# A change to a kernel

A Trainium2 kernel in raw Bass. Each change is traced through the code before it is run; then its result is given, and at the end why.

## The inputs

From the reference program:

~~~python
D_MODEL = 1024
BATCH = 1
SEQ = 256
DEPTH = 2
N_META = 16
D_FF = 2816
NORM_EPS = 1e-6
RET_HEADS = 4
RET_DK = 128
RET_DV = 128
RET_CHUNK = 128
GDN_HEADS = 4
GDN_DK = 128
GDN_DV = 128
GDN_CONV = 4
GDN_CHUNK = 64
GDN_QKV = 2 * GDN_HEADS * GDN_DK + GDN_HEADS * GDN_DV
SWA_HEADS = 8
SWA_KV_HEADS = 2
SWA_DH = 64
SWA_WINDOW = 128
SB_HEADS = 8
SB_DH = 64
ATT_BLOCK = 128
AB_WIDTHS = (RET_HEADS * RET_DK, RET_HEADS * RET_DK, RET_HEADS * RET_DV, RET_HEADS * RET_DV,
             GDN_QKV, GDN_HEADS * GDN_DV, GDN_HEADS, GDN_HEADS)
AB_IN = 2 * RET_HEADS * RET_DK + 2 * RET_HEADS * RET_DV + GDN_QKV + GDN_HEADS * GDN_DV + 2 * GDN_HEADS
AB_OUT = RET_HEADS * RET_DV + GDN_HEADS * GDN_DV
CD_WIDTHS = (SWA_HEADS * SWA_DH, SWA_KV_HEADS * SWA_DH, SWA_KV_HEADS * SWA_DH,
             SB_HEADS * SB_DH, SB_HEADS * SB_DH, SB_HEADS * SB_DH)
CD_IN = SWA_HEADS * SWA_DH + 2 * SWA_KV_HEADS * SWA_DH + 3 * SB_HEADS * SB_DH
_drawn_inputs = setup_inputs
def setup_inputs(seed: int = 0) -> dict:
    key = jax.random.key(seed)
    ks = jax.random.split(key, 16)
    f32 = jnp.float32
    n_even = (DEPTH + 1) // 2
    n_odd = DEPTH // 2
    def dense(k, shape, fan_in):
        return jax.random.normal(k, shape, f32) * fan_in ** -0.5
    x = jax.random.normal(ks[0], (BATCH, SEQ, D_MODEL), f32)
    meta_tokens = jax.random.normal(ks[1], (N_META, D_MODEL), f32)
    norm_gains = 1.0 + 0.01 * jax.random.normal(ks[2], (DEPTH, 6, D_MODEL), f32)
    ffn_w_gate = dense(ks[3], (DEPTH, 2, D_MODEL, D_FF), D_MODEL)
    ffn_w_up = dense(ks[4], (DEPTH, 2, D_MODEL, D_FF), D_MODEL)
    ffn_w_down = dense(ks[5], (DEPTH, 2, D_FF, D_MODEL), D_FF)
    ab_w_in = dense(ks[6], (n_even, D_MODEL, AB_IN), D_MODEL)
    ab_conv_w = dense(ks[7], (n_even, GDN_CONV, GDN_QKV), GDN_CONV)
    ab_a_log = jnp.log(jax.random.uniform(ks[8], (n_even, GDN_HEADS), f32, 1.0, 16.0))
    dt = jnp.exp(jax.random.uniform(ks[9], (n_even, GDN_HEADS), f32, math.log(1e-3), math.log(1e-1)))
    ab_dt_bias = dt + jnp.log(-jnp.expm1(-dt))
    ab_out_norm = 1.0 + 0.01 * jax.random.normal(ks[10], (n_even, GDN_DV), f32)
    ab_w_out = dense(ks[11], (n_even, AB_OUT, D_MODEL), AB_OUT)
    cd_w_in = dense(ks[12], (n_odd, D_MODEL, CD_IN), D_MODEL)
    cd_sinks = jax.random.normal(ks[13], (n_odd, SWA_HEADS), f32)
    cd_w_out = dense(ks[14], (n_odd, CD_OUT, D_MODEL), CD_OUT)
    return {"x": x, "meta_tokens": meta_tokens, "norm_gains": norm_gains,
            "ffn_w_gate": ffn_w_gate, "ffn_w_up": ffn_w_up, "ffn_w_down": ffn_w_down,
            "ab_w_in": ab_w_in, "ab_conv_w": ab_conv_w, "ab_a_log": ab_a_log, "ab_dt_bias": ab_dt_bias,
            "ab_out_norm": ab_out_norm, "ab_w_out": ab_w_out,
            "cd_w_in": cd_w_in, "cd_sinks": cd_sinks, "cd_w_out": cd_w_out}
def setup_inputs(seed=0):
    import zlib
    import numpy as np
    out = dict(_drawn_inputs(seed))
    spreads = {}
    factors = {'ab_out_norm': 8.0, 'cd_sinks': 8.0}
    for name, (base, spread) in spreads.items():
        noise = np.random.default_rng([zlib.crc32(name.encode()), seed]).standard_normal(out[name].shape)
        drawn = base * np.exp(spread * noise) if base else spread * noise
        out[name] = __import__('jax').numpy.asarray(drawn.astype(out[name].dtype))
    for name, factor in factors.items():
        out[name] = (out[name] * factor).astype(out[name].dtype)
    return out
~~~

## The kernel

This version passes the check below. Parts that the changes do not touch are left out, as marked.

~~~python
from contextlib import ExitStack
import concourse.bass as bass
from concourse import mybir
import numpy as np
F32 = mybir.dt.float32
F32R = mybir.dt.float32r
ALU = mybir.AluOpType
ACT = mybir.ActivationFunctionType
AX = mybir.AxisListType
P = 128
N_META = 16
SEQ = 256
T = N_META + SEQ
D = 1024
KD = D // P
FF = 2816
KF = FF // P
EPS = 1e-6
CB = 256
RAW = KD * CB
NR = 6
NW = 4
NPAIR = FF // CB
NBLK = D // CB
# ... lines 25 to 30 stand in the diff
EXP_SET = "natural_log_exp_and_others"
SILU_SET = "silu_and_others"
AB_IN = 4104
CD_IN = 2304
AB_CHUNKS = AB_IN // CB
CD_CHUNKS = CD_IN // CB
SUBLAYERS = [("ffn", 0), ("ab", 0), ("ffn", 0), ("ffn", 1), ("cd", 1), ("ffn", 1)]
SIZES = {"ffn": 2 * NPAIR + NDOWN, "ab": AB_CHUNKS + NBLK, "cd": CD_CHUNKS + NBLK}
# ... lines 39 to 49 left out
AB_ROT, AB_V = range(0, 4), range(4, 6)
HS, DH = 8, 64
# ... lines 52 to 55 left out
CD_ORDER = [3, 5, 4, 6, 2, 0, 1, 7, 8]
# ... lines 57 to 87 left out
class Steps:
    def __init__(self, engine, sem):
        self.engine, self.sem, self.n = engine, sem, 0
    def done(self, ins):
        ins.then_inc(self.sem, 1)
        self.n += 1
        self.engine.wait_ge(self.sem, self.n)
def build(nc, a, c, out):
    ctx = ExitStack()
    place = [nc.sbuf_base + (-nc.sbuf_base) % 64]
    def at(name, shape, dtype, where):
        return nc.alloc_sbuf_tensor_at(name, shape, dtype, offset=where)
# ... lines 100 to 106 left out
    def sem(name):
        return ctx.enter_context(nc.semaphore(name))
    with ctx:
        ring = place[0]
        raw = sb("raw", [NR, RAW])
        w_lo = at("w_lo", [P, NR, RAW], F32R, ring)
        w_hi = sb("w_hi", [NW, RAW], F32R)
        hT = sb("hT", [KD, T])
        yT = sb("yT", [KD, T])
# ... lines 116 to 120 left out
        ident = sb("ident", [P])
# ... lines 122 to 127 left out
        w_ba = sb("w_ba", [KD, 2 * HG])
# ... lines 129 to 134 left out
        y_sq = at("y_sq", [P, 2, 2, T], F32, scratch)
        h_sq = sb("h_sq", [KD // 2, 2, T])
        arena = place[0]
        hid_hi = at("hid_hi", [P, KF, T], F32R, arena)
# ... lines 139 to 147 stand in the diff
        gv = sb("gv", [HG, TP])
        gz = sb("gz", [HG, T])
        ba = sb("ba", [3, 2 * HG])
        beta9 = sb("beta9", [9])
# ... lines 152 to 195 left out
        before = sb("before", [SBW])
# ... lines 197 to 208 left out
        ps = ctx.enter_context(nc.psum_tensor("ps", [P, 8, BANK], F32))
# ... lines 210 to 216 left out
        s_raw = [sem(f"raw_loaded_{i}") for i in range(NR)]
        s_hi = sem("hi_split")
        s_lo = sem("lo_split")
        s_used = sem("chunk_used")
        s_silu = sem("silu_ready")
        s_hid = sem("hidden_ready")
        s_prod = sem("hidden_product_ready")
# ... lines 224 to 230 left out
        s_h = sem("h_group_ready")
        s_hsq = sem("h_squared")
        s_hadd = sem("h_squares_added")
        s_hsum = sem("h_squares_summed")
        s_pool = sem("pool_step")
        s_rstd = sem("rstd_ready")
        s_uhi = sem("u_hi_ready")
# ... lines 238 to 246 stand in the diff
        s_tab = sem("ab_tables_loaded")
        s_pads = sem("ab_pads_zeroed")
        s_wba = sem("ba_weights_scaled")
        s_ba = sem("ba_projected")
# ... lines 251 to 354 left out
        def over(col, shape):
            return col.unsqueeze(2).to_broadcast(shape)
        def mask(n, count):
            return masks[:, n:n + 1, :].to_broadcast([P, count, P])
        subs, n, f = [], 0, 0
        for kind, layer in SUBLAYERS:
            subs.append((kind, n, layer, f))
            n += SIZES[kind]
            f += kind == "ffn"
        n_chunks = n
# ... lines 365 to 370 stand in the diff
                    return KD
        def gain(layer, s, m):
            g = (layer * 6 + s) * KD + m
            return gains[:, g:g + 1]
        def norm_of(k):
            return 2 * (k % 3)
        def sum_bank(kind):
            return {"ffn": 3, "ab": 6, "cd": 7}[kind]
        def tokens(k):
            return slice(N_META if k == len(subs) - 1 else 0, T)
        def out_tokens(k):
            return slice(N_META if k >= len(subs) - 2 else 0, T)
        def rstd_two(slot, tok=slice(0, T)):
            return rstd[:, slot:slot + 1, tok].to_broadcast([P, 2, tok.stop - tok.start])
        def two(b, tok=slice(0, T)):
# ... lines 386 to 388 left out
        ffn_tokens = [tokens(k) for k, (kind, _, _, _) in enumerate(subs) if kind == "ffn"]
        def block_at(kind, i):
            return {"ffn": (0, 1, 2, 3), "ab": (2, 3, 0, 1), "cd": (0, 2, 1, 3)}[kind][i]
        XB = 2
        @block.sync
        def _(sp):
            sp.dma_start(ident[:, :], c["c_ident"]).then_inc(s_const, 16)
            sp.dma_start(x_tok[:, 0, :], a["x"][0, 0:P, :]).then_inc(s_in, 16)
            sp.dma_start(x_tok[:, 1, :], a["x"][0, P:2 * P, :]).then_inc(s_in, 16)
# ... lines 398 to 407 stand in the diff
                    wg = a["ffn_w_gate"][layer, f % 2].rearrange("(k p) c -> p k c", p=P)
                    wu = a["ffn_w_up"][layer, f % 2].rearrange("(k p) c -> p k c", p=P)
                    wd = a["ffn_w_down"][layer, f % 2].rearrange("(k p) c -> p k c", p=P)
                    for j in range(NPAIR - 1):
                        load(b + 2 * j, wg[:, :, j * CB:(j + 1) * CB])
                        load(b + 2 * j + 1, wu[:, :, j * CB:(j + 1) * CB])
                    if k == 0:
                        for dst, src in ((masks[:, :, :], c["c_masks"]), (swap[:, :], c["c_swap"]),
                                         (head_of[:, :], c["c_head_of"]),
                                         (w_ba[:, :, :], a["ab_w_in"][0, :, AB_CHUNKS * CB:AB_IN].rearrange(
                                             "(k p) c -> p k c", p=P)),
                                         (dt4[:, :], a["ab_dt_bias"].to_broadcast([P, HG])),
                                         (alog4[:, :], a["ab_a_log"].to_broadcast([P, HG])),
                                         (out_norm[:, :], a["ab_out_norm"].rearrange("o p -> p o"))):
# ... lines 422 to 427 stand in the diff
                if kind == "ab":
                    w_in = a["ab_w_in"][0].rearrange("(k p) c -> p k c", p=P)
                    w_out = a["ab_w_out"][0].rearrange("(k p) c -> p k c", p=P)
                    for n, (what, m) in enumerate(AB_ROLE):
                        c0 = AB_FIRST[what] + m * CB
                        load(b + n, w_in[:, :, c0:c0 + CB])
                        if n == 4:
                            sp.wait_ge(s_used, b + 1)
                            sp.wait_ge(s_hsum, k + 1)
                            sp.dma_start(rope[:, :, :], c["c_rope"]).then_inc(s_tab, 16)
                            sp.dma_start(decay[:, :, :], c["c_decay"]).then_inc(s_tab, 16)
                    for i in range(NBLK):
                        c0 = block_at("ab", i) * CB
                        load(b + AB_CHUNKS + i, w_out[:, :, c0:c0 + CB])
                if kind == "cd":
                    w_in = a["cd_w_in"][0].rearrange("(k p) c -> p k c", p=P)
                    w_out = a["cd_w_out"][0].rearrange("(k p) c -> p k c", p=P)
                    for n in range(CD_CHUNKS):
                        load(b + n, w_in[:, :, CD_ORDER[n] * CB:(CD_ORDER[n] + 1) * CB])
                        if n == 4:
                            sp.wait_ge(s_used, b + 1)
                            sp.wait_ge(s_hsum, k + 1)
                            sp.dma_start(window[:, :, :], c["c_window"]).then_inc(s_cdtab, 16)
                            sp.dma_start(before[:, :], c["c_before"]).then_inc(s_cdtab, 16)
                            sp.dma_start(sinks8[:, 1, :], a["cd_sinks"].to_broadcast([P, HS])).then_inc(s_cdtab, 16)
                            for h in range(4):
                                sp.dma_start(sinks2[h * TAIL:(h + 1) * TAIL, :],
                                             a["cd_sinks"][:, 2 * h:2 * h + 2].to_broadcast([TAIL, 2])).then_inc(s_cdtab, 16)
# ... lines 456 to 466 stand in the diff
            step = Steps(pool, s_pool)
            pool.memset(ones[:, :], 1.0).then_inc(s_ones, 1)
            for k, (kind, b, _, _) in enumerate(subs):
                if kind == "ab":
                    pool.wait_ge(s_used, b + 1)
# ... lines 472 to 479 left out
                    step.done(pool.tensor_tensor(dN[:, 8, :], dmat[:, 8, :], masks[:, LOWER32, :], ALU.mult))
# ... lines 481 to 489 left out
                if kind == "cd":
                    pool.wait_ge(s_used, b + 1)
# ... lines 492 to 494 left out
                    for x in range(2):
                        pool.wait_ge(s_ae, x + 1)
                        pool.tensor_tensor(zs[x][:, :, :], zs[x][:, :, :],
                                           before[:, :].unsqueeze(1).to_broadcast([P, 4, SBW]), ALU.mult).then_inc(s_am, 1)
        @block.scalar
        def _(act):
            step = Steps(act, s_act)
            def hi(n):
                if n >= n_chunks:
                    return
                act.wait_ge(s_raw[n % NR], 16 * (n // NR + 1))
                if n >= NW:
                    act.wait_ge(s_used, n - NW + 1)
                act.activation(w_hi[:, n % NW, 0:rows(n) * CB], raw[:, n % NR, 0:rows(n) * CB], ACT.Copy)\
                    .then_inc(s_hi, 1)
            def silu(f, j):
                act.wait_ge(s_gs, NPAIR * f + j + 1)
                g = gates[:, j % 2, :, ffn_tokens[f]]
                act.activation(g, g, ACT.Silu).then_inc(s_silu, 1)
            def hidden_hi(f, j):
                act.wait_ge(s_prod, 2 + NPAIR * f + j + 1)
# ... lines 516 to 518 left out
            def y_block(k, i, n):
                q, layer, blk = NBLK * k + i, subs[k][2], block_at(subs[k][0], i)
# ... lines 521 to 523 left out
                if last:
                    act.wait_ge(s_ytile, k + 1)
                    act.activation(y_sq[:, q % 2, 0, tok], ps[:, 2 * blk, tok], ACT.Square).then_inc(s_ysq0, 1)
                    act.activation(yT[:, 2 * blk, tok], ps[:, 2 * blk, tok], ACT.Copy,
                                   scale=gain(layer, norm_of(k) + 1, 2 * blk))
                act.wait_ge(s_used, n + 1)
                if last:
                    act.activation(y_sq[:, q % 2, 1, tok], ps[:, 2 * blk + 1, tok], ACT.Square).then_inc(s_ysq, 1)
                else:
                    act.activation(y_sq[:, q % 2, :, tok], two(2 * blk, tok), ACT.Square).then_inc(s_ysq, 1)
                for m in range(2 * blk + last, 2 * blk + 2):
                    act.activation(yT[:, m, tok], ps[:, m, tok], ACT.Copy, scale=gain(layer, norm_of(k) + 1, m))
            def inverse_root(slot, bank, log_scale, tok=slice(0, T)):
                step.done(act.activation(lnv[:, tok], ps[:, bank, tok], ACT.Ln, bias=EPS, scale=1.0 / D))
                act.activation(rstd[:, slot, tok], lnv[:, tok], ACT.Exp, bias=log_scale, scale=-0.5).then_inc(s_rstd, 1)
# ... lines 539 to 541 left out
            def pre_norm(k, kind, layer, b):
                def square(g):
                    act.activation(h_sq[:, g, :, :], hT[:, 2 * g:2 * g + 2, :], ACT.Square).then_inc(s_hsq, 1)
                for g in range(KD // 2):
                    for m in (2 * g, 2 * g + 1):
                        act.wait_ge(s_h, KD * k + m + 1)
# ... lines 548 to 558 left out
            def split_hi(half):
                act.wait_ge(s_m32, half + 1)
                if half == 0:
                    act.wait_ge(s_used, subs[1][1] + AB_CHUNKS)
                m = slice(4 * (half % 2), 4 * (half % 2) + 4)
                act.activation(u_hi[:, m, :], yT[:, m, :], ACT.Copy).then_inc(s_mhi, 1)
# ... lines 565 to 568 left out
            def ab(k, b):
                act.preload_act_table_set(SILU_SET)
                to = {"rg": rg, "gz": gz, "gq": gq, "gk": gk, "gv": gv}
                def l2_square(v, x, m, count):
                    act.wait_ge(s_csilu, (1, 2, 4)[v])
                    act.activation(l2sq[:, 0:count, :], x[:, m:m + count, 0:T], ACT.Square).then_inc(s_l2sq, 1)
                def l2_root(v, count):
# ... lines 576 to 580 left out
                    act.activation(l2r[:, 0:count, :], l2r[:, 0:count, :], ACT.Exp, scale=-0.5,
                                   bias=LN_QSCALE if v == 2 else 0.0).then_inc(s_l2r, 1)
                for st in range(AB_CHUNKS + 2):
# ... lines 584 to 596 left out
                    if 0 <= n < AB_CHUNKS:
# ... lines 598 to 602 left out
                        if n in AB_CONV[:-1]:
# ... lines 604 to 607 left out
                            for z in range(2):
                                t = 4 * ("gq", "gk", "gv").index(what) + 2 * m + z
                                ins = act.activation(cacc[:, q % 2, z, :], qraw[:, z, :], ACT.Copy,
                                                     scale=convw[:, 36 + t:37 + t])
# ... lines 612 to 632 left out
                    if st == 11:
# ... lines 634 to 639 left out
                        act.activation(small[:, 4, :].rearrange("p (t h) -> p t h", h=HG), ba[:, :, 0:HG], ACT.Exp,
                                       scale=-1.0).then_inc(s_xe, 1)
# ... lines 642 to 651 left out
                for lo_, hi_ in GROUPS:
                    act.activation(dmat[:, lo_:hi_, :], blocks(4 + lo_ // 4, lo_, hi_), ACT.Copy).then_inc(s_ATc, 1)
                split_hi(0)
                hi(b + AB_CHUNKS + 2)
                for r in range(3):
                    for g, (lo_, hi_) in enumerate(GROUPS):
                        act.wait_ge(s_round, 3 * r + g + 1)
                        for z in range(2 if r < 2 else 1):
                            src = blocks(4 * g + z, lo_, hi_) if g < 2 else ps[:, 2, z * P:(z + 1) * P]
                            ins = act.activation(PP[:, z, lo_:hi_, :], src, ACT.Copy)
                        ins.then_inc(s_P, 1)
                for m in range(3):
                    for g, (lo_, hi_) in enumerate(GROUPS[:2]):
                        act.wait_ge(s_w1, 2 * m + g + 1)
                        act.activation(w1[:, lo_:hi_, :], blocks(4 * g, lo_, hi_), ACT.Copy).then_inc(s_w1c, 1)
                for t, (lo_, hi_) in enumerate(GROUPS):
                    act.wait_ge(s_vn, t + 1)
                    act.activation(vnew[:, 0:hi_ - lo_, :], blocks(1, lo_, hi_), ACT.Copy).then_inc(s_vnc, 1)
                    act.wait_ge(s_o, t + 1)
                    act.activation(O[:, lo_:hi_, :], blocks(2, lo_, hi_), ACT.Copy).then_inc(s_oc2, 1)
                act.wait_ge(s_oc2, 3)
                act.activation(PP[:, 0, :, :], O, ACT.Square).then_inc(s_osq, 1)
                act.wait_ge(s_oss, 1)
                step.done(act.activation(r9[:, :], r9[:, :], ACT.Ln, bias=EPS, scale=1.0 / P))
                act.activation(r9[:, :], r9[:, :], ACT.Exp, scale=-0.5).then_inc(s_ort, 1)
                split_hi(1)
                out_projection(k, b + AB_CHUNKS)
            def cd(k, b):
                def stick_scores(x):
                    act.wait_ge(s_z, x + 1)
                    act.activation(zs[x][:, :, :], ps[:, 4:8, 0:SBW], ACT.Copy, scale=DH ** -0.5).then_inc(s_zc, 1)
# ... lines 683 to 685 left out
                def stick_exp(x):
                    act.wait_ge(s_aw, x + 1)
                    act.activation(zs[x][:, :, :], zs[x][:, :, :], ACT.Exp).then_inc(s_ae, 1)
                def stick_out(x):
                    act.wait_ge(s_so, x + 1)
                    act.activation(yT[:, 4 + 2 * x:6 + 2 * x, :], two(2), ACT.Copy).then_inc(s_soc, 1)
                def window_exps(u):
                    n, keys = unit_shape(u)
                    act.wait_ge(s_wm, u + 1)
                    for m in range(n):
                        act.activation(unit_probs(u)[:, m, :], unit_probs(u)[:, m, :], ACT.Exp,
                                       bias=wmx[:, u % 2, 0, m:m + 1], accum_out=wmx[:, u % 2, 2, m:m + 1])
                    act.activation(wmx[:, u % 2, 1, 0:n], wmx[:, u % 2, 3, 0:n], ACT.Exp).then_inc(s_we, 1)
                for st in range(1, CD_CHUNKS + 1):
# ... lines 700 to 703 left out
                    if st in (4, 6):
                        act.activation(lb[st // 6][:, :, :], lb[st // 6][:, :, :], ACT.Ln, bias=1.0).then_inc(s_sp, 1)
# ... lines 706 to 711 left out
                for t in range(3):
                    act.activation(sbv_tok[:, t, :], ps[:, 5 + t, :], ACT.Copy).then_inc(s_vTc, 1)
                for u in range(UNITS):
# ... lines 715 to 732 left out
                    src = ps[:, 6 + u % 2, :]
                    if u == 0:
                        act.activation(yT[:, 0:4, 0:P], blocks(6, 0, 4), ACT.Copy).then_inc(s_woc, 1)
                    elif u < 3:
                        act.activation(yT[:, 2 * u - 2:2 * u, P:2 * P], blocks(6 + u % 2, 0, 2), ACT.Copy).then_inc(s_woc, 1)
                    else:
                        act.activation(yT[:, 0:4, 2 * P:T], src[:, 0:64].rearrange("p (n c) -> p n c", c=16), ACT.Copy)\
                            .then_inc(s_woc, 1)
                act.wait_ge(s_woc, UNITS)
                act.activation(u_hi[:, 0:4, :], yT[:, 0:4, :], ACT.Copy).then_inc(s_mhi, 1)
                stick_out(1)
# ... lines 744 to 749 stand in the diff
                act.activation(hT[:, 4 * g:4 * g + 4, N_META + P:N_META + 2 * P],
                               ps[:, XB + 2 + g, :].rearrange("p (m t) -> p m t", m=4), ACT.Copy).then_inc(s_xc, 1)
                hi(g)
            act.wait_ge(s_gains, 1)
            for k, (kind, b, layer, f) in enumerate(subs):
                pre_norm(k, kind, layer, b)
                if kind == "ffn":
                    act.preload_act_table_set(SILU_SET)
                    silu(f, 0)
                    for s in range(1, NPAIR):
                        hi(b + 2 * s + 2)
                        hi(b + 2 * s + 3)
                        hidden_hi(f, s - 1)
                        silu(f, s)
# ... lines 764 to 769 stand in the diff
                            hi(n + t + 3)
                        y_block(k, blk, n + NT - 1)
                elif kind == "ab":
                    ab(k, b)
# ... lines 774 to 782 stand in the diff
            dve.sem_inc(s_hid, 2)
            dve.sem_inc(s_prod, 2)
            def lo(n):
                if n >= n_chunks:
                    return
                dve.wait_ge(s_hi, n + 1)
                src, dst = raw[:, n % NR, 0:rows(n) * CB], w_lo[:, n % NR, 0:rows(n) * CB]
                dve.tensor_tensor(dst, src, w_hi[:, n % NW, 0:rows(n) * CB].bitcast(F32), ALU.subtract)\
                    .then_inc(s_lo, 1)
            def scale_gate(b, f, j):
                dve.wait_ge(s_used, b + 2 * j + 1)
                dve.wait_ge(s_prod, NPAIR * f + j + 1)
# ... lines 795 to 797 left out
            def product(b, f, j):
                dve.wait_ge(s_used, b + 2 * j + 2)
                dve.wait_ge(s_silu, NPAIR * f + j + 1)
                dve.wait_ge(s_hid, NPAIR * f + j + 1)
# ... lines 802 to 804 left out
                dve.tensor_tensor(to, to, rstd_two(1, tok), ALU.mult).then_inc(s_prod, 1)
            def hidden_lo(f, j):
                dve.wait_ge(s_hhi, NPAIR * f + j + 1)
                to, tok = slice(2 * j, 2 * j + 2), ffn_tokens[f]
                dve.tensor_tensor(hid_lo[:, to, tok], prod[:, j % 2, :, tok], hid_hi[:, to, tok].bitcast(F32), ALU.subtract)\
                    .then_inc(s_hid, 1)
            def add_squares(k, blk):
# ... lines 812 to 814 left out
                if blk == 0:
                    if k:
                        dve.wait_ge(s_ysum, k)
                    dve.tensor_tensor(ss[:, tok], y_sq[:, q % 2, 0, tok], y_sq[:, q % 2, 1, tok], ALU.add).then_inc(s_ss, 1)
# ... lines 819 to 825 left out
            def update_h(k, m0, m1):
                m, tok = slice(m0, m1), out_tokens(k - 1)
                r = rstd[:, 0:1, tok].to_broadcast([P, m1 - m0, tok.stop - tok.start])
                step.done(dve.tensor_tensor(yT[:, m, tok], yT[:, m, tok], r, ALU.mult))
                dve.tensor_tensor(hT[:, m, tok], hT[:, m, tok], yT[:, m, tok], ALU.add).then_inc(s_h, m1 - m0)
            def input_lo(k, layer, g):
                for m in (2 * g, 2 * g + 1):
                    dve.wait_ge(s_uhi, KD * k + m + 1)
                    dve.scalar_tensor_tensor(u_lo[:, m, :], hT[:, m, :], gain(layer, norm_of(k), m),
                                             u_hi[:, m, :].bitcast(F32), ALU.mult, ALU.subtract).then_inc(s_ulo, 1)
            def make_input(k, kind, layer):
                if k:
                    dve.wait_ge(s_rstd, 2 * k)
                    update_h(k, 0, 1)
                    update_h(k, 1, 2)
# ... lines 841 to 850 stand in the diff
                dve.tensor_tensor(h_sq[:, 0, 0, :], h_sq[:, 0, 0, :], h_sq[:, 0, 1, :], ALU.add).then_inc(s_hadd, 1)
            def split_lo(half):
                dve.wait_ge(s_mhi, half + 1)
                m = slice(4 * (half % 2), 4 * (half % 2) + 4)
                dve.tensor_tensor(u_lo[:, m, :], yT[:, m, :], u_hi[:, m, :].bitcast(F32), ALU.subtract).then_inc(s_mlo, 1)
            def out_projection(k, b):
                for blk in range(NBLK):
                    lo(b + blk + 3)
                    add_squares(k, blk)
            def conv(n):
# ... lines 861 to 863 left out
                dve.wait_ge(s_used, subs[1][1] + n + 1)
# ... lines 865 to 871 left out
                for d in range(0 if own else 1, 4):
                    for m in range(2):
                        src = qraw[:, m, :]
# ... lines 875 to 882 left out
            def ab(k, b):
# ... lines 884 to 888 left out
                for st in range(AB_CHUNKS + 1):
# ... lines 890 to 940 left out
                    if n in AB_ROT:
# ... lines 942 to 948 left out
                        dve.tensor_tensor(to[:, m:m + 2, :], to[:, m:m + 2, :], rot[:, :, :], ALU.add).then_inc(s_rot, 1)
                        dve.wait_ge(s_rot, n + 1)
                    n = st - 1
                    if 0 <= n < AB_CHUNKS and n not in AB_CONV:
                        what, m = AB_ROLE[n]
                        dst = qraw[:, :, :] if n in AB_ROT else {"rv": rv, "rg": rg, "gz": gz}[what][:, 2 * m:2 * m + 2, :]
                        dve.wait_ge(s_used, b + n + 1)
                        dve.tensor_tensor(dst, two(2 * (n % 2)), rstd_two(1), ALU.mult).then_inc(s_evac, 1)
# ... lines 957 to 989 left out
                for g, (lo_, hi_) in enumerate(GROUPS):
                    src = blocks(4 + g, lo_, hi_) if g < 2 else ps[:, 7, 0:P].unsqueeze(1)
# ... lines 992 to 1001 left out
                for g, (lo_, hi_) in enumerate(GROUPS):
                    src = blocks(g, lo_, hi_) if g < 2 else ps[:, 7, P:2 * P].unsqueeze(1)
                    ins = dve.tensor_tensor(R[:, lo_:hi_, :], src, over(beta9[:, lo_:hi_], [P, hi_ - lo_, P]), ALU.mult)
                ins.then_inc(s_R, 1)
                for g, (lo_, hi_) in enumerate(GROUPS):
                    src = blocks(2 + g, lo_, hi_) if g < 2 else ps[:, 7, 0:P].unsqueeze(1)
# ... lines 1008 to 1013 left out
                for r in range(1, 4):
# ... lines 1015 to 1020 left out
                    for g, (lo_, hi_) in enumerate(GROUPS):
                        dve.wait_ge(s_round, 3 * r + g + 1)
                        src = [blocks(4 * g + 2 + z, lo_, hi_) if g < 2 else
# ... lines 1024 to 1042 left out
                for t, (lo_, hi_) in enumerate(GROUPS):
# ... lines 1044 to 1053 left out
                    if t == 1:
                        dve.wait_ge(s_o, 2)
                        step.done(dve.tensor_tensor(S[:, :, :], S[:, :, :], over(egl, [P, HG, P]), ALU.mult))
                        dve.tensor_tensor(S[:, :, :], S[:, :, :], blocks(3, 0, 4), ALU.add).then_inc(s_S, 1)
                dve.wait_ge(s_osq, 1)
                dve.tensor_reduce(r9[:, :], PP[:, 0, :, :], AX.X, ALU.add).then_inc(s_oss, 1)
# ... lines 1060 to 1063 left out
                for t, (c0, n) in enumerate(TOK):
                    src = blocks(t, 0, 4) if t < 2 else \
# ... lines 1066 to 1071 left out
            def cd(k, b):
# ... lines 1073 to 1076 left out
                def stick_log_rest(x):
                    dve.wait_ge(s_cdtab, 16 * 7)
                    step.done(dve.tensor_tensor(lm[x][:, :, :], lb[x][:, :, :], zs[x][:, :, :], ALU.subtract))
                    dve.tensor_tensor(lm[x][:, :, :], lm[x][:, :, :],
                                      before[:, :].unsqueeze(1).to_broadcast([P, 4, SBW]), ALU.mult).then_inc(s_lm, 1)
                def stick_exponents(x):
                    dve.wait_ge(s_cum, x + 1)
                    dve.tensor_tensor(zs[x][:, :, :], lb[x][:, :, :], ps[:, 4:8, 0:SBW], ALU.add).then_inc(s_aw, 1)
# ... lines 1085 to 1110 left out
                for st in range(1, CD_CHUNKS + 1):
# ... lines 1112 to 1115 left out
                    c_ = CD_ORDER[st - 1]
                    dve.wait_ge(s_used, b + st)
                    bank = 2 * ((st - 1) % 2)
                    if c_ == 2:
                        for head in range(2):
                            src = slice(head * DH, (head + 1) * DH)
# ... lines 1122 to 1138 left out
                step.done(dve.tensor_copy(sinks8[:, 0, :].rearrange("p (s a) -> p s a", s=2),
# ... lines 1140 to 1142 left out
                lo(b + CD_CHUNKS + 2)
                for u in range(UNITS):
                    if u + 1 < UNITS:
                        window_max(u + 1)
                    window_norm(u)
# ... lines 1148 to 1153 stand in the diff
            dve.tensor_copy(convw[:, :], ps[:, 1, 0:4 * 12]).then_inc(s_cwc, 1)
            dve.wait_ge(s_gains, 1)
            for g in range(2):
                dve.wait_ge(s_xT, 3 * g + 3)
                for t, (n, c0) in ((0, (P, N_META)), (2, (N_META, 0))):
                    src = ps[:, XB + 2 * t + g, 0:4 * n].rearrange("p (m t) -> p m t", m=4)
                    if t:
                        dve.wait_ge(s_xc, g + 1)
                    ins = dve.tensor_copy(hT[:, 4 * g:4 * g + 4, c0:c0 + n], src)
                ins.then_inc(s_h, 4)
                lo(g)
            for k, (kind, b, layer, f) in enumerate(subs):
                make_input(k, kind, layer)
                if k == 0:
                    lo(2)
                lo(b + 3)
                if kind == "ffn":
                    dve.wait_ge(s_rstd, 2 * k + 1)
                    scale_gate(b, f, 0)
                    for s in range(1, NPAIR):
                        product(b, f, s - 1)
                        lo(b + 2 * s + 2)
                        lo(b + 2 * s + 3)
                        scale_gate(b, f, s)
                        hidden_lo(f, s - 1)
# ... lines 1179 to 1184 stand in the diff
                        add_squares(k, blk)
                elif kind == "ab":
# ... lines 1187 to 1196 stand in the diff
                      tok=slice(0, T)):
                pe.wait_ge(s_lo, n + 1)
                for m in range(2):
                    for kk in range(rows(n)):
                        w = slice(kk * CB + m * P, kk * CB + m * P + P)
                        wh, wl = w_hi[:, n % NW, w], w_lo[:, n % NR, w]
                        o = ps[:, bank + m, tok]
                        pe.matmul(o, wh, rhs_hi[:, kk, tok], start=first and kk == 0, stop=False)
                        pe.matmul(o, wh, rhs_lo[:, kk, tok], start=False, stop=False)
                        ins = pe.matmul(o, wl, rhs_hi[:, kk, tok], start=False, stop=last and kk == rows(n) - 1)
# ... lines 1207 to 1210 left out
                ins.then_inc(s_used, 1)
            def first_tiles(k, n, bank, count):
                for z in range(count):
                    pe.wait_ge(s_lo, n + z + 1)
                tok = tokens(k)
                for g in range(KD // 2 + 1):
                    for lo_pass, g_ in ((False, g), (True, g - 1)):
                        if not 0 <= g_ < KD // 2:
                            continue
                        for kk in (2 * g_, 2 * g_ + 1):
                            pe.wait_ge(s_ulo if lo_pass else s_uhi, KD * k + kk + 1)
                            for z in range(count):
                                for m in range(2):
                                    w = slice(kk * CB + m * P, kk * CB + m * P + P)
                                    wh, wl = w_hi[:, (n + z) % NW, w], w_lo[:, (n + z) % NR, w]
                                    o = ps[:, bank + 2 * z + m, tok]
                                    if lo_pass:
                                        ins = pe.matmul(o, wh, u_lo[:, kk, tok], start=False, stop=kk == KD - 1,
                                                        skip_group_check=True)
# ... lines 1230 to 1232 left out
                ins.then_inc(s_used, count)
            def pair(b, f, j):
                pe.wait_ge(s_prod, NPAIR * f + j + 1)
# ... lines 1236 to 1241 left out
            def post_norm_sum(k):
# ... lines 1243 to 1246 left out
                pe.matmul(ps[:, 0, tok], ones[:, :], y_sq[:, 1, 1, tok], start=False, stop=True).then_inc(s_ysum, 1)
            def half_tile(n, bank, m, half, tok=slice(0, T)):
                for kk in range(4 * half, 4 * half + 4):
                    w = slice(kk * CB + m * P, kk * CB + m * P + P)
                    wh, wl = w_hi[:, n % NW, w], w_lo[:, n % NR, w]
                    for w_, u_ in ((wh, u_hi), (wh, u_lo), (wl, u_hi)):
# ... lines 1253 to 1258 stand in the diff
                def feat(x, q):
                    return x[:, q % 4, q // 4 * P:(q // 4 + 1) * P]
                def tails(bank, c0, x, rhs):
                    for h in range(HG):
# ... lines 1263 to 1404 left out
                for m in range(3):
# ... lines 1406 to 1413 left out
                    for g, (lo_, hi_) in enumerate(GROUPS[:2]):
                        pe.wait_ge(s_w1c, 2 * m + g + 1)
                        for q in range(lo_, hi_):
                            c_ = slice((q - lo_) * P, (q - lo_ + 1) * P)
# ... lines 1418 to 1470 left out
            def cd(k, b):
# ... lines 1472 to 1503 left out
                def window_scores(u):
                    if u:
                        pe.wait_ge(s_wst, u)
                    for h in range(HS):
                        s_, t_ = h % 2, h // 2
                        q, kk = cq[half(s_), t_, :], kdup[half(s_), h // 4, :]
# ... lines 1510 to 1540 left out
                for u in range(UNITS):
# ... lines 1542 to 1546 left out
                    for m in range(n):
                        src = unit_probs(u)[:, m, :]
# ... lines 1549 to 1580 left out
                for half_ in range(2):
                    pe.wait_ge(s_mlo, 3 + half_)
                    for i in range(2):
                        pe.wait_ge(s_lo, n + i + 1)
                        for m in range(2):
                            ins = half_tile(n + i, 2 * block_at("cd", i), m, half_, out_tokens(k))
                        if half_:
                            ins.then_inc(s_used, 1)
# ... lines 1589 to 1592 left out
            pe.transpose(ps[:, 0, 0:12 * KD], g_tok[:, :], ident[0:12 * KD, 0:12 * KD]).then_inc(s_gT, 1)
            pe.transpose(ps[:, 1, 0:4 * 12], cw_tok[:, :], ident[0:4 * 12, 0:4 * 12]).then_inc(s_cwT, 1)
            for g in range(2):
                for t, n in enumerate((P, P, N_META)):
                    for m in range(4):
                        src = x_tok[0:n, t, (4 * g + m) * P:(4 * g + m + 1) * P]
                        ins = pe.transpose(ps[:, XB + 2 * t + g, m * n:(m + 1) * n], src, ident[0:n, 0:n])
# ... lines 1600 to 1602 left out
            pe.wait_ge(s_h, KD)
            for k, (kind, b, layer, f) in enumerate(subs):
                if kind == "ffn":
                    pe.wait_ge(s_prod, NPAIR * f + 1)
                    first_tiles(k, b, pair_banks(0), 2)
                    pe.wait_ge(s_prod, NPAIR * f + 2)
                    tiles(b + 2, pair_banks(1), u_hi, u_lo, between=lambda: pre_norm_sum(k, kind), tok=tokens(k))
                    pe.wait_ge(s_rstd, 2 * k + 1)
# ... lines 1611 to 1616 stand in the diff
                            pe.wait_ge(s_hid, 2 + NPAIR * f + (k1 + 1) // 2)
                            tiles(b + 2 * NPAIR + NT * blk + t, 2 * blk, hid_hi[:, k0:k1, :], hid_lo[:, k0:k1, :],
                                  first=t == 0, last=t == NT - 1, final=blk == NBLK - 1 and t == NT - 1, tok=tokens(k))
                elif kind == "ab":
                    ab(k, b)
# ... lines 1622 to 1634 stand in the diff
    import concourse.bacc as bacc
    from concourse.bass_utils import run_bass_kernel_spmd
    nc = bacc.Bacc("TRN2", target_bir_lowering=False, num_devices=1)
    tables = shape_constants()
    arrays = {name: np.ascontiguousarray(inputs[name]) for name in INPUTS} | tables
    aps = {name: nc.dram_tensor(name, v.shape, mybir.dt.from_np(v.dtype), kind="ExternalInput").ap()
           for name, v in arrays.items()}
    out = nc.dram_tensor("out", (1, SEQ, D), F32, kind="ExternalOutput").ap()
    build(nc, aps, {name: aps[name] for name in tables}, out)
    return run_bass_kernel_spmd(nc, [arrays], core_ids=[0]).results[0]["out"]
~~~

## The check

Each version is built for the chip and then run in the instruction-level simulator with its race detector on. The run must end, and the outputs must be finite and agree with the reference within bounds. A version can fail by a data race, a semaphore race, a deadlock, NaN or inf, wrong values, a read of memory that it has not written, or a refusal by the build. The simulator fills memory that was never written with NaN and refuses most reads of bytes that still belong to an earlier tile. The race detector takes semaphore waits and drains, with what follows from them, as order. Queue order serves between TensorE's matmuls and transposes, except in the row-tile case below; on another engine it does not order a compute instruction's write after an earlier compute instruction's read, whatever the distance. It also counts as data races, when nothing orders them, two engines on one PSUM bank and 32-partition quadrant, reads included; two matmuls from different row tiles of one tiling mode into one bank and quadrant; and two Pool instructions in which different Q7 cores both read or both write the same 16 partitions, the cores being counted from each operand's start partition. A wait on an engine's compute instruction covers its earlier compute instructions. Most reads of SBUF or PSUM bytes last written under another tensor's name are refused, padding included.

## Change 1, to the kernel above

~~~diff
--- before.py
+++ after.py
@@ -25,6 +25,7 @@
 THIRDS = ((0, 8), (8, 15), (15, 22))
 NT = len(THIRDS)
 NDOWN = NBLK * NT
+LAST_ROWS = ((0, 4), (4, 8), (8, 12), (12, 16), (16, 19), (19, 22))
 BANK = 512
 LN_HALF = float(np.log(0.5))
 LN_QSCALE = float(-0.5 * np.log(128.0))
@@ -139,9 +140,14 @@
         hid_lo = at("hid_lo", [P, KF, T], F32R, arena + KF * T * 4)
         x_tok = at("x_tok", [P, 3, D], F32, arena)
         g_tok = at("g_tok", [12 * KD, P], F32, arena + 3 * D * 4)
-        o_tok = at("o_tok", [P, 2, D], F32, arena)
         cw_tok = at("cw_tok", [4 * 12, P], F32, arena + 3 * D * 4 + P * 4)
-        assert arena + 2 * KF * T * 4 <= nc.sbuf_usable_end
+        h_tok = at("h_tok", [P, 2, D], F32, arena + 2 * KF * T * 4)
+        g_row = at("g_row", [P, D], F32, arena + 2 * KF * T * 4 + 2 * D * 4)
+        y_sums = at("y_sums", [P, 2, 2], F32, arena + 2 * KF * T * 4 + 3 * D * 4)
+        y_root = at("y_root", [P, 2], F32, arena + 2 * KF * T * 4 + 3 * D * 4 + 64)
+        assert arena + 2 * KF * T * 4 + 3 * D * 4 + 128 <= nc.sbuf_usable_end
+        y_tok = yT[:, :, :].rearrange("p m t -> p (m t)")[:, 0:2 * D].rearrange("p (t c) -> p t c", c=D)
+        y_sq_tok = y_sq[:, :, :, :].rearrange("p a b t -> p (a b t)")[:, 0:BANK]
         place[0] = scratch
         gq = sb("gq", [HG, TP])
         gk = sb("gk", [HG, TP])
@@ -238,9 +244,14 @@
         s_ulo = sem("u_lo_ready")
         s_act = sem("act_step")
         s_dve = sem("dve_step")
-        s_oT = sem("output_transposed")
-        s_oa = sem("first_output_tile_copied")
-        s_oc = sem("second_output_tile_copied")
+        s_grow = sem("last_gain_row_loaded")
+        s_hT = sem("last_input_transposed")
+        s_htok = sem("last_input_copied")
+        s_yt = sem("last_y_ready")
+        s_yts = sem("last_y_squared")
+        s_ytot = sem("last_y_squares_added")
+        s_yroot = sem("last_y_root_ready")
+        s_otok = sem("output_ready")
         s_out = sem("output_stored")
         s_cwT = sem("conv_weights_transposed")
         s_cwc = sem("conv_weights_copied")
@@ -365,6 +376,9 @@
         def rows(n):
             for kind, b, _, _ in subs:
                 if b <= n < b + SIZES[kind]:
+                    if b + SIZES[kind] == n_chunks and n - b >= 2 * NPAIR:
+                        k0, k1 = LAST_ROWS[(n - b - 2 * NPAIR) % len(LAST_ROWS)]
+                        return 2 * (k1 - k0)
                     if kind == "ffn" and n - b >= 2 * NPAIR:
                         k0, k1 = THIRDS[(n - b - 2 * NPAIR) % NT]
                         return k1 - k0
@@ -398,10 +412,10 @@
             sp.dma_start(x_tok[0:N_META, 2, :], a["meta_tokens"]).then_inc(s_in, 16)
             sp.dma_start(cw_tok[:, :], a["ab_conv_w"][0].rearrange("k (m p) -> (k m) p", p=P)).then_inc(s_in, 16)
             sp.dma_start(g_tok[:, :], a["norm_gains"].rearrange("l s (m p) -> (l s m) p", p=P)).then_inc(s_in, 16)
-            def load(n, src):
+            def load(n, src, cols=CB):
                 if n >= NR:
                     sp.wait_ge(s_used, n - NR + 1)
-                dst = raw[:, n % NR, 0:rows(n) * CB].rearrange("p (k c) -> p k c", c=CB)
+                dst = raw[:, n % NR, 0:rows(n) * CB].rearrange("p (k c) -> p k c", c=cols)
                 sp.dma_start(dst, src).then_inc(s_raw[n % NR], 16)
             for k, (kind, b, layer, f) in enumerate(subs):
                 if kind == "ffn":
@@ -422,6 +436,13 @@
                             sp.dma_start(dst, src).then_inc(s_const, 16)
                     load(b + 2 * NPAIR - 2, wg[:, :, FF - CB:FF])
                     load(b + 2 * NPAIR - 1, wu[:, :, FF - CB:FF])
+                    if k == len(subs) - 1:
+                        sp.dma_start(g_row[:, :], a["norm_gains"][layer, norm_of(k) + 1:norm_of(k) + 2, :].to_broadcast([P, D]))\
+                            .then_inc(s_grow, 16)
+                        for z in range(2):
+                            for i, (k0, k1) in enumerate(LAST_ROWS):
+                                load(b + 2 * NPAIR + len(LAST_ROWS) * z + i, wd[:, k0:k1, z * BANK:(z + 1) * BANK], BANK)
+                        continue
                     for blk in range(NBLK):
                         for t, (k0, k1) in enumerate(THIRDS):
                             load(b + 2 * NPAIR + NT * blk + t, wd[:, k0:k1, blk * CB:(blk + 1) * CB])
@@ -456,11 +477,11 @@
                     for i in range(NBLK):
                         c0 = block_at("cd", i) * CB
                         load(b + CD_CHUNKS + i, w_out[:, :, c0:c0 + CB])
-            for g in range(2):
-                cols = slice(g * BANK, (g + 1) * BANK)
-                for t, copied in enumerate((s_oa, s_oc)):
-                    sp.wait_ge(copied, g + 1)
-                    sp.dma_start(out[0, t * P:(t + 1) * P, cols], o_tok[:, t, cols]).then_inc(s_out, 16)
+            for t in range(2):
+                for z in range(2):
+                    cols = slice(z * BANK, (z + 1) * BANK)
+                    sp.wait_ge(s_otok, 2 * t + z + 1)
+                    sp.dma_start(out[0, t * P:(t + 1) * P, cols], y_tok[:, t, cols]).then_inc(s_out, 16)
             sp.wait_ge(s_out, 64)
         @block.gpsimd
         def _(pool):
@@ -744,6 +765,28 @@
                 act.wait_ge(s_soc, 2)
                 act.activation(u_hi[:, 4:8, :], yT[:, 4:8, :], ACT.Copy).then_inc(s_mhi, 1)
                 out_projection(k, b + CD_CHUNKS)
+            def last_down(f, b):
+                n = b + 2 * NPAIR
+                for i in range(2):
+                    hi(n + i + 3)
+                for t in range(2):
+                    for z in range(2):
+                        act.wait_ge(s_hT, 2 * t + z + 1)
+                        act.activation(h_tok[:, t, z * BANK:(z + 1) * BANK], ps[:, 4 + 2 * t + z, :], ACT.Copy)\
+                            .then_inc(s_htok, 1)
+                for z in range(2):
+                    for i in range(len(LAST_ROWS)):
+                        if z or i > 1:
+                            hi(n + len(LAST_ROWS) * z + i + 3)
+                    for t in range(2):
+                        act.wait_ge(s_yt, 2 * z + t + 1)
+                        act.activation(y_sq_tok, ps[:, 2 * z + t, :], ACT.Square, accum_out=y_sums[:, t, z:z + 1])\
+                            .then_inc(s_yts, 1)
+                        if z:
+                            act.wait_ge(s_ytot, t + 1)
+                            step.done(act.activation(y_root[:, t:t + 1], y_root[:, t:t + 1], ACT.Ln, bias=EPS, scale=1.0 / D))
+                            act.activation(y_root[:, t:t + 1], y_root[:, t:t + 1], ACT.Exp, bias=LN_HALF, scale=-0.5)\
+                                .then_inc(s_yroot, 1)
             act.preload_act_table_set(EXP_SET)
             for g in range(2):
                 act.wait_ge(s_xT, 3 * g + 2)
@@ -764,6 +807,9 @@
                     hidden_hi(f, NPAIR - 1)
                     hi(b + 2 * NPAIR + 2)
                     act.preload_act_table_set(EXP_SET)
+                    if k == len(subs) - 1:
+                        last_down(f, b)
+                        break
                     for blk in range(NBLK):
                         n = b + 2 * NPAIR + NT * blk
                         for t in range(NT):
@@ -774,9 +820,6 @@
                 else:
                     cd(k, b)
                 post_norm(k, kind)
-            for g in range(2):
-                act.wait_ge(s_oT, 2 * g + 1)
-                act.activation(o_tok[:, 0, g * BANK:(g + 1) * BANK], ps[:, 2 + g, :], ACT.Copy).then_inc(s_oa, 1)
         @block.vector
         def _(dve):
             step = Steps(dve, s_dve)
@@ -841,10 +884,7 @@
                 for g in range(KD // 2):
                     if k and g + 1 < KD // 2:
                         update_h(k, 2 * g + 2, 2 * g + 4)
-                    if k < len(subs):
-                        input_lo(k, layer, g)
-                if k == len(subs):
-                    return
+                    input_lo(k, layer, g)
                 for g in range(1, KD // 2):
                     dve.wait_ge(s_hsq, KD // 2 * k + g + 1)
                     step.done(dve.tensor_tensor(h_sq[:, 0, :, :], h_sq[:, 0, :, :], h_sq[:, g, :, :], ALU.add))
@@ -1148,6 +1188,26 @@
                 split_lo(2)
                 split_lo(3)
                 out_projection(k, b + CD_CHUNKS)
+            def last_down(f, b):
+                n = b + 2 * NPAIR
+                for z in range(2):
+                    cols = slice(z * BANK, (z + 1) * BANK)
+                    for i in range(len(LAST_ROWS)):
+                        lo(n + len(LAST_ROWS) * z + i + 3)
+                    if z == 0:
+                        dve.wait_ge(s_grow, 16)
+                        dve.wait_ge(s_htok, 4)
+                    for t in range(2):
+                        dve.wait_ge(s_yts, 2 * z + t + 1)
+                        if z:
+                            dve.tensor_tensor(y_root[:, t:t + 1], y_sums[:, t, 0:1], y_sums[:, t, 1:2], ALU.add).then_inc(s_ytot, 1)
+                        step.done(dve.tensor_tensor(y_tok[:, t, cols], ps[:, 2 * z + t, :], g_row[:, cols], ALU.mult))
+                        if z:
+                            dve.wait_ge(s_yroot, t + 1)
+                            for x in range(2):
+                                c_ = slice(x * BANK, (x + 1) * BANK)
+                                dve.scalar_tensor_tensor(y_tok[:, t, c_], y_tok[:, t, c_], y_root[:, t:t + 1], h_tok[:, t, c_],
+                                                         ALU.mult, ALU.add).then_inc(s_otok, 1)
             dve.wait_ge(s_gT, 1)
             dve.tensor_copy(gains[:, :], ps[:, 0, 0:12 * KD]).then_inc(s_gains, 1)
             dve.wait_ge(s_cwT, 1)
@@ -1179,6 +1239,9 @@
                     product(b, f, NPAIR - 1)
                     hidden_lo(f, NPAIR - 1)
                     lo(b + 2 * NPAIR + 2)
+                    if k == len(subs) - 1:
+                        last_down(f, b)
+                        break
                     for blk in range(NBLK):
                         for t in range(NT):
                             lo(b + 2 * NPAIR + NT * blk + t + 3)
@@ -1187,10 +1250,6 @@
                     ab(k, b)
                 else:
                     cd(k, b)
-            make_input(len(subs), "none", 0)
-            for g in range(2):
-                dve.wait_ge(s_oT, 2 * g + 2)
-                dve.tensor_copy(o_tok[:, 1, g * BANK:(g + 1) * BANK], ps[:, 4 + g, :]).then_inc(s_oc, 1)
         @block.tensor
         def _(pe):
             def tiles(n, bank, rhs_hi, rhs_lo, first=True, last=True, final=False, between=None,
@@ -1253,6 +1312,36 @@
                         ins = pe.matmul(ps[:, bank + m, tok], w_, u_[:, kk, tok], start=kk == 0 and w_ is wh and u_ is u_hi,
                                         stop=kk == KD - 1 and w_ is wl, skip_group_check=True)
                 return ins
+            def last_down(f, b):
+                for z in range(2):
+                    for i, (k0, k1) in enumerate(LAST_ROWS):
+                        n = b + 2 * NPAIR + len(LAST_ROWS) * z + i
+                        pe.wait_ge(s_lo, n + 1)
+                        pe.wait_ge(s_hid, 2 + NPAIR * f + (k1 + 1) // 2)
+                        for t in range(2):
+                            o, tok = ps[:, 2 * z + t, :], slice(N_META + t * P, N_META + (t + 1) * P)
+                            for kk in range(k0, k1):
+                                w = slice((kk - k0) * BANK, (kk - k0 + 1) * BANK)
+                                wh, wl = w_hi[:, n % NW, w], w_lo[:, n % NR, w]
+                                pe.matmul(o, hid_hi[:, kk, tok], wh, start=kk == 0, stop=False, skip_group_check=True)
+                                pe.matmul(o, hid_hi[:, kk, tok], wl, start=False, stop=False, skip_group_check=True)
+                                ins = pe.matmul(o, hid_lo[:, kk, tok], wh, start=False, stop=kk == KF - 1,
+                                                skip_group_check=True)
+                            if k1 == KF:
+                                ins.then_inc(s_yt, 1)
+                                ins = None
+                        if ins is None:
+                            pe.sem_inc(s_used, 1)
+                        else:
+                            ins.then_inc(s_used, 1)
+                        if z == 0 and i == 0:
+                            pe.wait_ge(s_prod, 2 + NPAIR * f + NPAIR)
+                            for t in range(2):
+                                for g in range(2):
+                                    for m in range(4):
+                                        src = hT[:, 4 * g + m, N_META + t * P:N_META + (t + 1) * P]
+                                        ins = pe.transpose(ps[:, 4 + 2 * t + g, m * P:(m + 1) * P], src, ident[:, :])
+                                    ins.then_inc(s_hT, 1)
             def mm(o, lhsT, rhs, start=True, stop=True):
                 return pe.matmul(o, lhsT, rhs, start=start, stop=stop, skip_group_check=True)
             def ab(k, b):
@@ -1611,6 +1700,10 @@
                     tiles(b + 3, pair_banks(1) + 2, u_hi, u_lo, tok=tokens(k))
                     for j in range(2, NPAIR):
                         pair(b, f, j)
+                    if k == len(subs) - 1:
+                        pe.wait_ge(s_prod, 2 + NPAIR * f + NPAIR - 1)
+                        last_down(f, b)
+                        break
                     for blk in range(NBLK):
                         pe.wait_ge(s_prod, 2 + NPAIR * f + NPAIR - 1 + (blk > 0))
                         for t, (k0, k1) in enumerate(THIRDS):
@@ -1622,13 +1715,6 @@
                 else:
                     cd(k, b)
                 post_norm_sum(k)
-            for g in range(2):
-                for t in range(2):
-                    pe.wait_ge(s_h, KD * len(subs) + 4 * g + 4)
-                    for m in range(4):
-                        src = hT[:, 4 * g + m, N_META + t * P:N_META + (t + 1) * P]
-                        ins = pe.transpose(ps[:, 2 + 2 * t + g, m * P:(m + 1) * P], src, ident[:, :])
-                    ins.then_inc(s_oT, 1)
 INPUTS = ["x", "meta_tokens", "norm_gains", "ffn_w_gate", "ffn_w_up", "ffn_w_down", "ab_w_in", "ab_conv_w",
           "ab_a_log", "ab_dt_bias", "ab_out_norm", "ab_w_out", "cd_w_in", "cd_sinks", "cd_w_out"]
 def kernel(**inputs):
~~~

### Trace

1. Diff, hunk by hunk.
- `LAST_ROWS`: six row ranges of the 22 down-projection rows.
- SBUF: `o_tok` goes. `h_tok`, `g_row`, `y_sums` and `y_root` sit after the two hid tensors. `y_tok` and `y_sq_tok` are views of `yT` and `y_sq`.
- Semaphores: three out, eight in.
- `rows(n)`: new branch for the last FFN's down chunks.
- SP: `load` takes `cols`; a `g_row` DMA; 12 last loads; new output stores.
- ACT, DVE and PE each gain `last_down` and a `break`; the old final transposes, copies and `make_input(len(subs), ...)` go.

2. Chunk sizes. `SIZES["ffn"]` is 22 + 12 = 34, and the new loop makes 2 * 6 = 12 down chunks, so numbering holds. Rows are 2 * 4 = 8 or 2 * 3 = 6, so at most 8 * 256 = 2048 = `RAW`. With `cols=512` the destination is 4 x 512 or 3 x 512, matching `wd[:, k0:k1, z * BANK:...]`. PE slices `(kk - k0) * BANK` stay inside.

3. SBUF. The hid pair is 2 * 22 * 272 * 4 = 47872 bytes. The additions are 12288 + 128 bytes. The base of `arena` is in lines left out, so the assert cannot be summed. `y_sums` has 16 bytes and `y_root` starts 64 later. `y_tok` needs 2048 of 2176 floats of `yT`; `y_sq_tok` needs 512 of 1088.

4. Is `g_row` loaded over live bytes? Attention tensors overlay that area. The DMA follows `load(b + 21)`, which waited `s_used >= b + 16`. Those tiles come after `s_prod` and `s_uhi` of this FFN, hence after `cd` on DVE and ACT. The last use of the overlay lies before that.

5. PSUM. Call n0 = b + 22. z = 0 uses banks 0 and 1 after `s_prod` 2 + 11f + 10, the same threshold as the old first block. Then PE waits `2 + NPAIR * f + NPAIR` and transposes into banks 4 to 7; z = 1 uses banks 2 and 3. ACT reads bank 0 after `s_yt` 1 while PE writes bank 1, and DVE reads a bank only after `s_yts`. No bank is shared at one time. Each output is one 512-column bank, with `start=kk == 0` once per bank.

6. Hidden rows. The waits on `s_hid` are 2 + 11f + (2, 4, 6, 8, 10, 11) for k1 = 4, 8, 12, 16, 19, 22. Row 18 belongs to pair 9, covered by 10. Row 21 is covered by 11. Token columns 16..143 and 144..271 lie in `tokens(k)`.

7. Progress. ACT: hi(n0+3) needs `s_used` n0; hi(n0+4) needs n0+1, given by PE's i = 0. Then it takes `s_hT` 1..4, posted after i = 0. Middle trip: hi(n0+8) needs n0+5, given by i = 4. DVE lo(n0+8) follows `s_hi`. PE's i = 5 needs only lo(n0+5). DVE then waits `s_htok` 4 and `s_yts` 1, which ACT supplies. In z = 1, ACT waits `s_ytot` 1 and DVE posts it before waiting `s_yroot` 1. hi(n0+12) returns. No cycle appears.

8. Mathematics. `norm_of(5) + 1` is 5, the last gain row. y * gain * exp(-0.5 ln(mean + EPS) + `LN_HALF`) + h gives half the normed y plus h. `hT` holds the updated residual, since PE waited a late `s_prod` of DVE. `h_tok` columns z come from hT tiles 4z..4z+3, as required. `s_otok` counts 2t + x + 1 agree with SP's 2t + z + 1.

9. Same-engine hazards. DVE's `y_tok` product is fenced by `step.done`. `y_root` Ln is fenced by `step.done` before Exp. DVE writes `y_tok` over `yT` that `update_h` read; DVE has since waited `s_uhi`, which follows `s_h`. ACT rewrites `y_sq_tok` without reading it: write after write on a strict FIFO engine. PE has finished the old `y_sq` long before.

10. Who frees a weight slot? For k1 == KF:
`ins.then_inc(s_yt, 1)`, `ins = None`, and after both t, `pe.sem_inc(s_used, 1)`.
Chunks 0..4 post `s_used` on a matmul, on completion. Chunks 5 and 11 post it from a separate instruction. Does that instruction follow the matmuls' completion? The Trainium skill's PSUM page says that semaphore operations are sequencer-only, that the sequencer waits only for prior instructions to be dispatched, and that a trailing increment is not a completion signal; a drain would be needed. None is printed between.

11. Readers of that increment. ACT's hi(n0+9) waits `s_used >= n0+6` and overwrites the `w_hi` slot of n0+5. But ACT already waited `s_yt` 2, posted by the last matmul of z = 0, so that reuse is ordered.

12. SP's load(n0+11) waits `s_used >= n0 + 11 - 6 + 1 = n0+6`, then writes raw slot (n0+5) % 6. `w_lo` is placed `at(... ring)`, the same bytes as `raw`, and PE's chunk n0+5 reads `w_lo[:, n % NR, w]` in that slot. SP never waits `s_yt`. The earlier loads n0+6..n0+10 wait for at most n0+5. The sole order between the DMA write and the matmuls of chunk n0+5 is the bare increment.

13. Concretely: PE dispatches chunk 5's 2 * 3 * 3 = 18 matmuls, within a 64-deep queue, then the sequencer increments. SP can then start the DMA while those matmuls still read `w_lo`. A second effect: this increment can land before chunk n0+4's completion increment, so load(n0+10) and hi(n0+8), which wait for n0+5, may be met by the wrong one. That is a semaphore race on the same count.

14. Chunk 11's bare increment frees nothing, since no further load waits on it. The opening `dve.sem_inc` lines have no earlier reads to cover, so they are not the same use.

15. Forecast. Addresses, counts, banks and arithmetic close. What remains open is `pe.sem_inc(s_used, 1)` after chunk n0+5: the `raw`/`w_lo` slot is rewritten by load(n0+11) with no completion order against PE's reads. A data race is the likeliest report, with a semaphore race on `s_used` close behind. It would pass only if the increment is taken as following the matmuls' completion.

Verdict before the run: it fails with a data race (chance of passing: 40 in 100).

### Result

The version failed with a semaphore race.

~~~text
SemaphoreRace: PE (I-12096) increments semaphore 115:chunk_used from 162 to 163 and is not ordered after SP (I-493)'s wait for it >= 160, which can be met by PE (I-12029) (incremented it to 160) and also by this update: on hardware the wait may pass after either.
~~~

## Trying a fix

Steps 10 and 13 found this fault. The last FFN starts at b = 135, so n0 = 157: the increment from 162 to 163 is the bare `pe.sem_inc(s_used, 1)` of chunk n0+5, and SP's wait for 160 belongs to load(n0+8). A wait on `s_yt` must precede it.

~~~diff
--- before.py
+++ after.py
@@ -1332,4 +1332,5 @@
                                 ins = None
                         if ins is None:
+                            pe.wait_ge(s_yt, 2 * z + 2)
                             pe.sem_inc(s_used, 1)
                         else:
~~~

PE posts `s_yt` 2z + 2 on the last matmul of each half, and a wait on it covers PE's earlier matmuls. The bare increment then follows every increment that SP counted and every read of the slot that load(n0+11) rewrites. Chunk 11 gets the same cure. Counts do not change, and no other engine must act for the wait, so no cycle forms. The remaining risk is a second fault, such as an overlay in left-out lines. Chance of passing: 84 in 100.

The patched version failed with a data race.

~~~text
RaceCondition: Single-core race (core 0)
WRITE(y_sq_72) without proper synchronization with prior op WRITE(y_sq_72) which is Activation instruction #552, but this WRITE is only synchronized with Activation instructions through #548.
Prior Instruction I-1746 : ACT Activation wait:S[last_y_ready]>=1 out=[dt.float32@y_sq_72_set:[[1088, 128], [1, 512]], dt.float32@y_sums_81_set:[[4, 128], [1, 1]]] in=[dt.float32@ps_set:[[4096, 128], [1, 512]], 0, 1, 0] func=ActivationFunctionType.Square  update:S[last_y_squared]++1
Current Instruction I-1748 : ACT Activation wait:S[last_y_ready]>=2 out=[dt.float32@y_sq_72_set:[[1088, 128], [1, 512]], dt.float32@y_sums_81_set+2:[[4, 128], [1, 1]]] in=[dt.float32@ps_set+512:[[4096, 128], [1, 512]], 0, 1, 0] func=ActivationFunctionType.Square  update:S[last_y_squared]++1
~~~

### A second try, on top of the first

The first fault is gone: the message no longer names `s_used`, and ACT now reports another fault that the semaphore race hid. I-1746 is the Square of z = 0, t = 0 (`s_yt` >= 1), and I-1748 is that of t = 1 (`s_yt` >= 2, `y_sums` offset 2). Both write the same 512 floats of `y_sq`, because `y_sq_tok` is one view used for all four passes. ACT is ordered only through its instruction #548, while the first Square is #552; step 9 relied on the engine's FIFO for this write after write. Each Square needs a wait for the previous one. Since `s_yts` counts these Squares, 2z + t of them have been posted before the current one. Two alternating slots would still meet again at z = 1, so the wait goes before every Square but the first.

~~~diff
--- before.py
+++ after.py
@@ -781,4 +781,6 @@
                     for t in range(2):
                         act.wait_ge(s_yt, 2 * z + t + 1)
+                        if z or t:
+                            act.wait_ge(s_yts, 2 * z + t)
                         act.activation(y_sq_tok, ps[:, 2 * z + t, :], ACT.Square, accum_out=y_sums[:, t, z:z + 1])\
                             .then_inc(s_yts, 1)
~~~

The waits ask for 1, 2 and 3, which ACT's own earlier Squares post, so no cycle can form and each rewrite of `y_sq_tok` follows the last completed one. `y_sums` columns are distinct, `y_root` steps and `y_tok` products are already fenced by `step.done`, and the two final DVE writes per tile use separate columns. What remains is a later fault in the z = 1 tail or the output stores that neither run reached. Chance of passing: 85 in 100.

The patched version passed the check.

The run confirms that both patches together pass the check; the patched version was not run on a chip. They cure both faults and give up overlap: PE waits out chunk 5 before chunk 6, and ACT its first Square before the second. The wait after chunk 11 orders nothing that was exposed: PE's `s_lo` wait for chunk 11 already follows the last waits on `s_used`, SP's for 163 and ACT's for 165, and PE has no work after it. "must precede it" is too strong, since chunk n0+5's last matmul could carry `s_used` if ACT waited for that count in place of `s_yt` 2. "Each Square needs a wait" is false: DVE's `s_yts` waits, through `s_lo` and `s_yt`, then `s_ytot`, already order the last two. Two slots would suffice.

## Why change 1 failed

The deciding rule is in the Trainium skill's PSUM page: semaphore operations run on the sequencer, which waits for dispatch and not completion, so a completion increment belongs on the producing instruction or on a drain. A wait for the producer before the bare increment serves as well. For a wait for at least a count, an increment that it did not count is safe when it is ordered after the wait or after the increments that the wait counted; this one was ordered after neither. Before the change every down chunk's `s_used` rode on its last matmul, and matmuls complete in program order. A chip would be harmed: SP could overwrite a `raw`/`w_lo` slot still being read.

The second rule is the checker's: issue order on ACT does not order two writes to the same bytes; a semaphore wait does. Nothing reads `y_sq_tok`, so no output depended on it: the second patch meets the checker's rule and protects no result.

The trace in hindsight. Step 15 ranked wrongly. Steps 10 to 13 found the bare increment and named both effects, but the data race was called likeliest through `load(n0+11)`, whose wait is 163. Step 13 saw the overtaking only for the wait of 162. It stopped there, without asking how many matmul increments could still be pending. Counting back gives 24 + 18 + 18 = 60 matmuls after chunk n0+2's last one, within the 64-deep queue it cited. So `load(n0+8)`, waiting for 160, is exposed and comes earlier in SP's program than `load(n0+11)`. The overwrite of chunk n0+5's slot remains likely real, but no run shows it; the patched version orders it. Step 10's "a drain would be needed" is too strict, since the wait on `s_yt` was enough.

Step 9 closed the `y_sq_tok` rewrites on ACT's strict FIFO, which is an order of issue and not proof of completed writes. The second run refused exactly that form, and the patched version, with waits on `s_yts`, passed.

To carry over. When a change replaces an increment attached to a matmul by a bare `sem_inc` on the same counting semaphore, check every earlier threshold that pending matmul increments were to meet, beginning with the lowest, before looking for the data it exposes. Check that rewrites of a shared scratch tile are ordered by waits too, directly or through other engines, even on one engine and even if nothing reads it.
